# A change to a kernel

A Trainium2 kernel in raw Bass. Each change is traced through the code before it is run; then its result is given, and at the end why.

## The inputs

From the reference program:

~~~python
D_MODEL = 1024
BATCH = 1
SEQ = 1024
DEPTH = 1
DEC_BATCH = 8
DEC_SEQ = 16
PAST_LEN = 256
CHUNK = 64
Q_BLOCK = 128
RET_HEADS = 8
RET_HD = 64
FOX_HEADS = 8
FOX_HD = 64
D_RET = RET_HEADS * RET_HD
D_FOX = FOX_HEADS * FOX_HD
D_MIX = D_RET + D_FOX
IN_COLS = 4 * D_RET + 3 * D_FOX + FOX_HEADS
SPLITS = [D_RET, 2 * D_RET, 3 * D_RET, 4 * D_RET, 4 * D_RET + D_FOX, 4 * D_RET + 2 * D_FOX, 4 * D_RET + 3 * D_FOX]
ROPE_BASE = 10000.0
N_KEYS = 128
N_EXPERTS = N_KEYS * N_KEYS
PEER_HEADS = 8
PEER_DKEY = 256
PEER_HALF = PEER_DKEY // 2
PEER_TOPK = 16
PEER_BLOCK = 128
EPS = 1e-6
kernel_name = 'retention_fox_peer_streaming_step'
F32 = jnp.float32
_drawn_inputs = setup_inputs
def setup_inputs(seed: int = 0) -> dict:
    key = jax.random.key(seed)
    ks = jax.random.split(key, 20)
    nrm = jax.random.normal
    return {
        'x_prompt': nrm(ks[0], (BATCH, SEQ, D_MODEL), F32),
        'x_sample': nrm(ks[1], (DEC_BATCH, DEC_SEQ, D_MODEL), F32),
        'cache_fox_k': nrm(ks[2], (DEPTH, DEC_BATCH, PAST_LEN, FOX_HEADS, FOX_HD), F32),
        'cache_fox_v': nrm(ks[3], (DEPTH, DEC_BATCH, PAST_LEN, FOX_HEADS, FOX_HD), F32),
        'cache_fox_logf': jax.nn.log_sigmoid(2.0 + nrm(ks[4], (DEPTH, DEC_BATCH, PAST_LEN, FOX_HEADS), F32)),
        'state_ret': 0.5 * nrm(ks[5], (DEPTH, DEC_BATCH, RET_HEADS, RET_HD, RET_HD), F32),
        'norm1_g': 1.0 + 0.02 * nrm(ks[6], (DEPTH, D_MODEL), F32),
        'w_in': nrm(ks[7], (DEPTH, D_MODEL, IN_COLS), F32) * (D_MODEL ** -0.5),
        'b_f': 2.0 + 0.5 * nrm(ks[8], (DEPTH, FOX_HEADS), F32),
        'fox_qn_g': 1.0 + 0.02 * nrm(ks[9], (DEPTH, FOX_HEADS, FOX_HD), F32),
        'fox_kn_g': 1.0 + 0.02 * nrm(ks[10], (DEPTH, FOX_HEADS, FOX_HD), F32),
        'ret_out_g': 1.0 + 0.02 * nrm(ks[11], (DEPTH, RET_HEADS, RET_HD), F32),
        'fox_out_g': 1.0 + 0.02 * nrm(ks[12], (DEPTH, FOX_HEADS, FOX_HD), F32),
        'w_out': nrm(ks[13], (DEPTH, D_MIX, D_MODEL), F32) * (D_MIX ** -0.5),
        'norm2_g': 1.0 + 0.02 * nrm(ks[14], (DEPTH, D_MODEL), F32),
        'peer_wq': nrm(ks[15], (DEPTH, D_MODEL, PEER_HEADS * PEER_DKEY), F32) * (D_MODEL ** -0.5),
        'peer_keys': nrm(ks[16], (DEPTH, 2, PEER_HEADS, N_KEYS, PEER_HALF), F32) * (PEER_HALF ** -0.5),
        'peer_u': nrm(ks[17], (DEPTH, N_EXPERTS, D_MODEL), F32) * (D_MODEL ** -0.5),
        'peer_v': nrm(ks[18], (DEPTH, N_EXPERTS, D_MODEL), F32) * (PEER_HEADS ** -0.5),
    }
def setup_inputs(seed=0):
    import zlib
    import numpy as np
    out = dict(_drawn_inputs(seed))
    spreads = {}
    factors = {'fox_qn_g': 3.387,
     'fox_kn_g': 2.723,
     'ret_out_g': 12.222,
     'fox_out_g': 7.645,
     'norm2_g': 7.889}
    for name, (base, spread) in spreads.items():
        noise = np.random.default_rng([zlib.crc32(name.encode()), seed]).standard_normal(out[name].shape)
        drawn = base * np.exp(spread * noise) if base else spread * noise
        out[name] = __import__('jax').numpy.asarray(drawn.astype(out[name].dtype))
    for name, factor in factors.items():
        out[name] = (out[name] * factor).astype(out[name].dtype)
    return out
~~~

## The kernel

This version passes the check below. Parts that the changes do not touch are left out, as marked.

~~~python
import math
import numpy as np
import concourse.bass as bass
from concourse import mybir
from contextlib import ExitStack
F32 = mybir.dt.float32
BF16 = mybir.dt.bfloat16
U32 = mybir.dt.uint32
I32 = mybir.dt.int32
ALU = mybir.AluOpType
ACT = mybir.ActivationFunctionType
AX = mybir.AxisListType
P = 128
D = 1024
KC = D // P
NP_TOK, NB, NS, PAST = 1024, 8, 16, 256
TILES = (NP_TOK + NB * NS) // P
PT = NP_TOK // P
ST = PT
NH, HD = 8, 64
GW = NH * HD
# ... lines 22 to 24 left out
TOPK, NKEY, PH = 16, 128, 8
GELU_C = 2.0 * math.sqrt(2.0 / math.pi)
def emit(nc, a):
    ctx = ExitStack()
    with ctx:
# ... lines 30 to 33 left out
        Hreg = flat("Hreg", KC * P * TILES)
        Wreg = flat("Wreg", 2 * KC * GW)
        Rreg = flat("Rreg", 4 * TILES * GW)
        mixo = sb("mixo", [P, TILES, 2 * GW])
        Xreg = flat("Xreg", 4384)
        hT = Hreg[:, :].rearrange("p (k n) -> p k n", k=KC)
        wbuf = Wreg[:, :].rearrange("p (s k c) -> p s k c", s=2, k=KC)
        quarter = TILES * GW
# ... lines 42 to 45 left out
        ident = sb("ident", [P, P])
# ... lines 47 to 59 left out
        nhalf = sb("nhalf", [P, NH])
        gain_fox = sb("gain_fox", [P, GW])
        grow = sb("grow", [P, D])
        bfb = sb("bfb", [P, NH])
        ffw = sb("ffw", [P, KC, NH])
        lgf = sb("lgf", [P, TILES, NH])
        lgfT = Hreg[0:NH, 7040:7040 + TILES * P]
        small = sb("small", [P, 64])
        def bc(ap, shape):
            return ap.to_broadcast(shape)
# ... lines 70 to 81 left out
                def sem(name):
                    used.append(nc.alloc_semaphore(f"{name}_{len(phases)}"))
                    return used[-1]
# ... lines 85 to 87 left out
                body(block, sem, ps)
        def phase_norm(block, sem, ps):
            const_in = sem("const_in")
# ... lines 91 to 97 stand in the diff
            tp = [ps(f"tp{i}", [P, 4, P]) for i in range(4)]
            masks = Xreg[:, 4 * D:4 * D + P + NS]
            loads = [(ident, a["c_ident"]), (causal, a["c_causal"]), (masks, a["c_masks"]), (cosn, a["c_cos"]), (nsin, a["c_nsin"]), (psin, a["c_psin"]),
                     (dec, a["c_dec"]), (sdec, a["c_sdec"]), (bind, a["c_bind"]), (iota, a["c_iota"])]
            grows = [(gain_fq, a["fox_qn_g"]), (gain_fk, a["fox_kn_g"]), (gain_ret, a["ret_out_g"]),
                     (gain_fox[:, :], a["fox_out_g"])]
# ... lines 104 to 108 left out
            def _(sp):
                for t in range(TILES):
# ... lines 111 to 116 stand in the diff
                    act.dma_start(dst[tuple(slice(None) for _ in dst.shape)], src).then_inc(const_in, 16)
                for dst, g in grows:
# ... lines 119 to 124 left out
                def evacuate(t):
                    act.wait_ge(tr_done, t + 1)
                    nc.scalar.copy(hT[:, 0:4, t * P:(t + 1) * P], tp[2 * (t % 2)][:, :, :]).then_inc(ev_done, 1)
                for t in range(TILES):
                    act.wait_ge(x_in[t % 2], 16 * (t // 2 + 1))
                    nc.scalar.activation(junk, xt[:, t % 2, :], ACT.Square,
                                         accum_out=small[:, t:t + 1]).then_inc(sq_done, 1)
                    act.wait_ge(sq_done, t + 1)
# ... lines 133 to 136 left out
            def _(pool):
                nc.gpsimd.memset(nhalf[:, :], -0.5).then_inc(pool_step, 1)
                pool.wait_ge(pool_step, 1)
                for t in range(TILES):
                    pool.wait_ge(sq_done, t + 1)
                    nc.gpsimd.tensor_scalar(small[:, 16 + t:17 + t], small[:, t:t + 1], 1.0 / D, EPS,
                                            ALU.mult, ALU.add).then_inc(pool_step, 1)
                    pool.wait_ge(pool_step, t + 2)
                    nc.gpsimd.tensor_tensor(small[:, 32 + t:33 + t], small[:, 16 + t:17 + t], nhalf[:, 0:1],
                                            ALU.pow).then_inc(rs_done, 1)
            @block.vector
            def _(dve):
# ... lines 149 to 152 left out
                for t in range(TILES + 1):
                    if t < TILES:
                        dve.wait_ge(rs_done, t + 1)
                        if t >= 2:
                            dve.wait_ge(tr_done, t - 1)
                        nc.vector.scalar_tensor_tensor(out=xs[:, t % 2, :], in0=xt[:, t % 2, :],
                                                       scalar=small[:, 32 + t:33 + t], in1=grow1,
                                                       op0=ALU.mult, op1=ALU.mult).then_inc(xs_done, 1)
                    if t >= 1:
                        dve.wait_ge(tr_done, t)
                        nc.vector.tensor_copy(hT[:, 4:8, (t - 1) * P:t * P],
                                              tp[2 * ((t - 1) % 2) + 1][:, :, :]).then_inc(ev2_done, 1)
            @block.tensor
            def _(pe):
                pe.wait_ge(const_in, n_const)
                for t in range(TILES):
# ... lines 169 to 172 left out
                    for k in range(KC):
                        last = nc.tensor.transpose(tp[2 * (t % 2) + k // 4][:, k % 4, :],
                                                   xs[:, t % 2, k * P:(k + 1) * P], ident[:, :])
                    last.then_inc(tr_done, 1)
        RQ, RK, RV, RG, FQ, FK, FV = range(7)
        def projection(groups):
            def body(block, sem, ps):
                steps = [(g, t) for g in groups for t in range(TILES)]
                turned = [n for n, (g, _) in enumerate(steps) if g in (RQ, RK, FQ, FK)]
# ... lines 182 to 184 left out
                w_in = [sem(f"w_in{i}") for i in range(2)]
# ... lines 186 to 189 left out
                with_ff = FV in groups
                if with_ff:
                    sq_done, ss_done, rs_done = sem("sq_done"), sem("ss_done"), sem("rs_done")
# ... lines 193 to 199 stand in the diff
                ffpt = ps("ffpt", [NH, 2, 512])
                tmp = Xreg[:, 0:8 * GW].rearrange("p (s c) -> p s c", s=8)
                ffx = Xreg[:, 8 * GW:8 * GW + 4 * TILES * NH].rearrange("p (s t h) -> p s t h", s=4, t=TILES)
                def heads(ap):
                    return ap.rearrange("p (h d) -> p h d", h=NH)
                @block.sync
                def _(sp):
# ... lines 207 to 212 stand in the diff
                                     .rearrange("(k p) c -> p k c", p=P)).then_inc(w_in[gi % 2], 16)
                    outs = 0
                    for n, (g, t) in enumerate(steps):
                        if g == FK:
                            sp.wait_ge(rot_done, order[n] + 1)
                            src, dk = kn[:, t, :], "new_fox_k"
                        elif g == FV:
                            sp.wait_ge(v_done, t + 1)
                            src, dk = vn[:, t, :], "new_fox_v"
                        else:
                            continue
                        dst = a[dk + "_p"][0, 0, t * P:(t + 1) * P].rearrange("n h d -> n (h d)") if t < PT else \
                            a[dk + "_s"][0].rearrange("b n h d -> (b n) (h d)")
                        sp.dma_start(dst, src).then_inc(out_done, 16)
# ... lines 227 to 237 left out
                def _(pe):
                    def turn(n):
# ... lines 240 to 244 left out
                        src = tmp[:, 6 + m % 2, :] if g in (RQ, FQ) else kn[:, t, :]
                        for r in range(PAIRS):
                            last = nc.tensor.transpose(tp[m % 2][:, r, :], src[:, r * P:(r + 1) * P], ident[:, :])
# ... lines 248 to 262 stand in the diff
                            last = nc.tensor.matmul(z[n % 3][:, :], hT[:, k, t * P:(t + 1) * P],
                                                    wbuf[:, gi % 2, k, :], start=(k == 0), stop=(k == KC - 1))
# ... lines 265 to 273 left out
                    if with_ff:
                        pe.wait_ge(ff_log, 1)
                        for t in range(TILES):
                            if t == PT:
                                pe.wait_ge(ffT, 1)
                            last = nc.tensor.transpose(ffpt[:, (t // 4) % 2, (t % 4) * P:(t % 4 + 1) * P],
                                                       lgf[:, t, :], ident[:, :])
# ... lines 281 to 283 left out
                def _(act):
                    def evacuate(n):
                        m = order[n]
                        g, t = steps[n]
                        act.wait_ge(tr_done, m + 1)
# ... lines 289 to 294 stand in the diff
                        nc.scalar.activation(ffx[:, 2], ffx[:, 1], ACT.Exp, scale=-1.0).then_inc(ff_exp, 1)
                        act.wait_ge(ff_e1, 1)
                        nc.scalar.activation(ffx[:, 1], ffx[:, 3], ACT.Ln).then_inc(ff_ln, 1)
                    for n, (g, t) in enumerate(steps):
                        if g in (RV, FV):
                            act.wait_ge(z_done, n + 1)
                            nc.scalar.copy(vn[:, t, :], z[n % 3][:, :]).then_inc(z_free[n % 3], 1)
                            act.wait_ge(z_free[n % 3], n // 3 + 1)
                            act.sem_inc(v_done, 1)
                        if g in (FQ, FK):
                            m = norder[n]
                            act.wait_ge(z_done, n + 1)
                            if m >= 2:
                                act.wait_ge(ss_done, m - 1)
                            nc.scalar.activation(tmp[:, m % 2, :], z[n % 3][:, :], ACT.Square).then_inc(sq_done, 1)
                        if g == RG:
                            m = norder[n]
                            if m >= 2:
                                act.wait_ge(ss_done, m - 1)
                            nc.scalar.activation(tmp[:, m % 2, :], mixo[:, t, 0:GW], ACT.Square).then_inc(sq_done, 1)
# ... lines 315 to 317 left out
                            nc.scalar.activation(tmp[:, 2 + m % 2, :], z[n % 3][:, :], ACT.Exp,
                                                 scale=-1.0).then_inc(gate_exp, 1)
# ... lines 320 to 324 left out
                    if with_ff:
                        act.wait_ge(tr_done, len(order) + 1)
                        nc.scalar.copy(lgfT[:, 0:NP_TOK], ffpt[:, :, :].rearrange("h a n -> h (a n)")).then_inc(ffT, 1)
# ... lines 328 to 330 left out
                def _(pool):
                    steps_done = 0
                    for m, n in enumerate(normed):
                        g, t = steps[n]
                        o = 8 * (m % 2)
                        pool.wait_ge(ss_done, m + 1)
                        nc.gpsimd.tensor_scalar(small[:, 16 + o:24 + o], small[:, o:o + 8], 1.0 / HD, EPS,
                                                ALU.mult, ALU.add).then_inc(pool_step, 1)
                        steps_done += 1
                        pool.wait_ge(pool_step, steps_done)
                        ins = nc.gpsimd.tensor_tensor(small[:, 32 + o:40 + o], small[:, 16 + o:24 + o],
                                                      nhalf[:, :], ALU.pow)
                        if g == FQ:
                            ins.then_inc(pool_step, 1)
                            steps_done += 1
                            pool.wait_ge(pool_step, steps_done)
                            ins = nc.gpsimd.tensor_scalar(small[:, 32 + o:40 + o], small[:, 32 + o:40 + o],
                                                          -(HD ** -0.5), None, ALU.mult)
                        ins.then_inc(rs_done, 1)
                @block.vector
                def _(dve):
# ... lines 352 to 356 left out
                    if with_ff:
                        dve.wait_ge(ff_done, 1)
                        nc.vector.tensor_tensor(ffx[:, 0], ffp[:, :, :], bc(bfb[:, :].unsqueeze(1), [P, TILES, NH]),
                                                ALU.add).then_inc(ff_z, 1)
# ... lines 361 to 579 left out
        def phase_fox(block, sem, ps):
# ... lines 581 to 612 left out
            kt_mm, kt_ev, ss_done, smin, sexp, spn = (sem(x) for x in ("kt_mm", "kt_ev", "ss_done", "smin", "sexp", "spn"))
# ... lines 614 to 789 left out
            def _(dve):
# ... lines 791 to 805 left out
                for n in range(NSTEP + 3):
# ... lines 807 to 829 left out
                    if n >= 3:
# ... lines 831 to 834 left out
                        nc.vector.tensor_scalar(mixo[:, i, GW + h * HD:GW + (h + 1) * HD], ov[:, :],
                                                mn[:, m % 4, 2:3], None, ALU.mult).then_inc(norm_done, 1)
                for b in range(NB):
                    dve.wait_ge(ss_done, b + 1)
                    nc.vector.tensor_reduce(mn[:, 0, 0:1], sp_[1][:, 0:272], AX.X, ALU.min).then_inc(smin, 1)
# ... lines 840 to 844 left out
                    nc.vector.tensor_scalar(pns, pn, mn[:, 0, 2:3], None, ALU.mult).then_inc(spn, 1)
# ... lines 846 to 851 left out
        wout = Wreg[:, :].rearrange("p (k c) -> p k c", k=KC)
        NSEG = 2 * PH
        wq = Rreg[:, 0:KC * 2048].rearrange("p (k c) -> p k c", k=KC)
        keysT = Rreg[:, 16384:18432].rearrange("p (s n) -> p s n", s=NSEG)
        def phase_peer(block, sem, ps):
            NU = NV = 8
            NI, ND = 4, 4
            xns, xcur, xb = (Hreg[:, i * D:(i + 1) * D] for i in (0, 1, 3))
            xT = Hreg[:, 4096:5120].rearrange("p (k n) -> p k n", k=KC)
            qTs = Hreg[:, 5120:7168].rearrange("p (s n) -> p s n", s=NSEG)
# ... lines 862 to 880 left out
            cand = Xreg[:, X0 + 1808:X0 + 3856].rearrange("p (h n) -> p h n", h=PH)
# ... lines 882 to 884 left out
            diag = sb("diag", [P, ND, P])
            tp = ps("btp", [P, 8, P])
# ... lines 887 to 899 stand in the diff
            xsq, xrs, xn_done = sem("xsq"), sem("xrs"), sem("xn_done")
            x1_out, xn_out = [sem("x1_out0"), sem("x1_out1")], [sem("xn_out0"), sem("xn_out1")]
            u_in = [sem(f"u_in{i}") for i in range(NU)]
            v_in = [sem(f"v_in{i}") for i in range(NV)]
# ... lines 904 to 910 stand in the diff
            RLINKS, ELINKS = 22, 6
            u_tab, v_tab = a["peer_u"][0], a["peer_v"][0]
# ... lines 913 to 917 left out
            def wait(engine, semaphore, value):
                if isinstance(value, int):
                    engine.wait_ge(semaphore, value)
                else:
                    after(engine, semaphore, value)
            @block.sync
            def _(sp):
                def load_route(t):
                    wait(sp, R["xt_mm"], t)
                    wait(sp, xcopy, t)
                    sp.dma_start(xns, a["xn"][bass.ds(t, 1)].rearrange("a p d -> (a p) d")).then_inc(R["xn_in"], 16)
                def store(t):
                    wait(sp, y_out, t + 1)
                    dst = a["y_sample"].rearrange("b t d -> (b t) d") if isinstance(t, int) and t == ST else \
                        a["y_prompt"][0, bass.ds(t * P, P), :]
                    sp.dma_start(dst, xb).then_inc(out_done, 16)
# ... lines 934 to 940 stand in the diff
                             .rearrange("p a c -> p (a c)")).then_inc(g2_in, 16)
                for k in range(KC):
                    sp.dma_start(wq[:, k, :], a["peer_wq"][0, k * P:(k + 1) * P, :]).then_inc(wq_in, 16)
                sp.dma_start(keysT, a["keys_t"]).then_inc(wq_in, 16)
                for t in range(TILES):
                    sp.wait_ge(x1_done, t + 1)
                    sp.dma_start(a["x1"][t], xt[t % 2]).then_inc(x1_out[t % 2], 16)
                    sp.wait_ge(xn_done, t + 1)
                    sp.dma_start(a["xn"][t], xn[t]).then_inc(xn_out[t % 2], 16)
                    if t + 2 < TILES:
                        sp.wait_ge(x1_out[t % 2], 16 * (t // 2 + 1))
                        src = a["x_prompt"][0, (t + 2) * P:(t + 3) * P, :] if t + 2 < PT else \
                            a["x_sample"].rearrange("b t d -> (b t) d")
                        sp.dma_start(xt[t % 2], src).then_inc(x_in[t % 2], 16)
                    if t == 0:
                        sp.wait_ge(xn_out[0], 16)
                        sp.wait_ge(x1_out[0], 16)
                        sp.dma_start(xns, a["xn"][0]).then_inc(R["xn_in"], 16)
# ... lines 959 to 974 left out
            def _(pool):
                def load_numbers(t, h):
                    g = t * PH + h
                    if h == 0:
                        wait(pool, R["route_done"], t + 1)
                    if not (isinstance(g, int) and g < NI):
                        wait(pool, v_used, (g - NI + 1) * TOPK)
                    nc.gpsimd.tensor_copy(islot[:, h % NI, :],
                                          idx2[:, bass.ds((t % 2) * P + h * TOPK, TOPK)]).then_inc(idx_done, 1)
                    wait(pool, idx_done, g + 1)
                def gather_u(t, h, i):
                    g = t * PH + h
                    if not (isinstance(g, int) and g == 0 and i < NU):
                        wait(pool, u_used, g * TOPK + i - NU + 1)
# ... lines 989 to 991 left out
                def gather_v(t, h, i):
                    g = t * PH + h
                    if not (isinstance(g, int) and g == 0 and i < NV):
                        wait(pool, v_used, g * TOPK + i - NV + 1)
# ... lines 996 to 1008 left out
                def rsqrt(out, tmp, ssq, scale, half, done):
                    nc.gpsimd.tensor_scalar(tmp, ssq, scale, EPS, ALU.mult, ALU.add).then_inc(pstep, 1)
                    steps_done[0] += 1
# ... lines 1012 to 1025 stand in the diff
                turns(pool, lambda t: turn(t, first=True), turn, turn)
                for i in range(TOPK):
                    gather_v(TILES - 1, PH - 1, i)
            @block.scalar
            def _(act):
                def evacuate_x(t):
# ... lines 1032 to 1040 stand in the diff
                def gate_exp(t):
                    wait(act, R["csub"], t + 1)
                    nc.scalar.activation(ef, ef, ACT.Exp).then_inc(R["gexp"], 1)
                def gelu_exp(t, h):
                    wait(act, gel1, t * PH + h + 1)
                    nc.scalar.activation(g2[:, :], g1[:, :], ACT.Exp, scale=-1.0).then_inc(gel2, 1)
                def diagonals(t, h):
                    g = t * PH + h
                    wait(act, gw_done, g + 1)
                    for i in range(TOPK):
                        if not (isinstance(g, int) and g == 0 and i < ND):
                            wait(act, v_used, g * TOPK + i - ND + 1)
                        nc.scalar.activation(diag[:, i % ND, :], ident[:, :], ACT.Copy,
                                             scale=gw[:, h % 2, i:i + 1]).then_inc(diag_done, 1)
                def turn(t, first=False, last=False):
                    for h in range(PH):
# ... lines 1057 to 1059 left out
                            diagonals(t - 1, PH - 1)
                        gelu_exp(t, h)
                        if not last:
# ... lines 1063 to 1070 stand in the diff
                            elif h == 6:
                                gate_exp(t + 1)
                def square(t):
                    act.wait_ge(x1_done, t + 1)
                    if t >= 1:
# ... lines 1076 to 1124 stand in the diff
                                                    start=True, stop=True)
                        last.then_inc(R["s_mm"], 1)
                def add_v(t, h):
# ... lines 1128 to 1138 left out
                def turn(t, first=False, last=False):
                    for h in range(PH):
                        if h:
                            add_v(t, h - 1)
                        elif not first:
# ... lines 1144 to 1153 stand in the diff
                    pe.wait_ge(mix_done, t + 1)
                    if t >= 1:
                        pe.wait_ge(ev_a, t)
                        pe.wait_ge(ev_v, t)
                    for k in range(KC):
# ... lines 1159 to 1186 stand in the diff
                pe.wait_ge(x1_done, TILES)
                turns(pe, lambda t: turn(t, first=True), turn, lambda t: turn(t, last=True))
                add_v(TILES - 1, PH - 1)
            @block.vector
            def _(dve):
                def dot(t, h, between):
                    g = t * PH + h
                    for i in range(TOPK):
                        if i in between:
                            between[i]()
                        wait(dve, u_in[i % NU], 32 * g + 16 * (i // NU) + 16)
                        nc.vector.scalar_tensor_tensor(out=junk, in0=ub[:, i % NU, :], scalar=1.0, in1=xcur,
                                                       op0=ALU.mult, op1=ALU.mult,
                                                       accum_out=dots[:, h % 2, i:i + 1]).then_inc(u_used, 1)
                        wait(dve, u_used, g * TOPK + i + 1)
                def weights(t, h):
# ... lines 1203 to 1205 left out
                    def link(ins):
                        k[0] += 1
                        ins.then_inc(elink, 1)
                        wait(dve, elink, ELINKS * g + k[0])
# ... lines 1210 to 1213 left out
                    wait(dve, gel2, g + 1)
# ... lines 1215 to 1217 left out
                    if not (isinstance(g, int) and g < 2):
                        wait(dve, diag_done, (g - 1) * TOPK)
                    nc.vector.tensor_tensor(gw[:, h % 2, :], g1[:, :],
                                            gate2[:, bass.ds((t % 2) * P + h * TOPK, TOPK)],
                                            ALU.mult).then_inc(gw_done, 1)
                    assert k[0] == ELINKS
                def finish(t):
                    wait(dve, v_used, (t + 1) * P)
                    wait(dve, xb_in, 16 * t + 16)
                    nc.vector.tensor_tensor(xb, yp[:, :], xb, ALU.add).then_inc(y_out, 1)
                rcount = [0]
                def rlink(t, ins):
                    rcount[0] += 1
                    ins.then_inc(R["rlink"], 1)
                    wait(dve, R["rlink"], RLINKS * t + rcount[0])
                def keep_x(t):
                    wait(dve, R["xn_in"], 16 * t + 16)
                    nc.vector.tensor_copy(xcur, xns).then_inc(xcopy, 1)
                    wait(dve, xcopy, t + 1)
                def top_keys(t, part):
                    if part == 0:
                        wait(dve, R["s_ev"], 4 * t + 4)
                        for s in range(NSEG):
                            last = nc.vector.max(vals[:, s, 0:8], sc[:, s, :])
                        rlink(t, last)
                        for s in range(NSEG):
                            nc.vector.max_index(idx[:, s, 0:8], vals[:, s, 0:8], sc[:, s, :])
                            last = nc.vector.match_replace(sc2[:, s, :], vals[:, s, 0:8], sc[:, s, :], -3e38)
                        rlink(t, last)
                    else:
                        for s in range(NSEG):
                            last = nc.vector.max(vals[:, s, 8:16], sc2[:, s, :])
                        rlink(t, last)
                        for s in range(NSEG):
                            last = nc.vector.max_index(idx[:, s, 8:16], vals[:, s, 8:16], sc2[:, s, :])
                        rlink(t, last)
                def top_sums(t, part):
                    cand2 = sc2.rearrange("p (h a) n -> p h (a n)", a=2)
                    if part == 0:
                        v4 = vals.rearrange("p (h a) n -> p h a n", a=2)
                        nc.vector.tensor_copy(fidx, idx)
                        rlink(t, nc.vector.tensor_tensor(cand.rearrange("p h (i j) -> p h i j", i=TOPK),
                                                         bc(v4[:, :, 0, :].unsqueeze(3), [P, PH, TOPK, TOPK]),
                                                         bc(v4[:, :, 1, :].unsqueeze(2), [P, PH, TOPK, TOPK]),
                                                         ALU.add))
                        for h in range(PH):
                            last = nc.vector.max(cval[:, h, 0:8], cand[:, h, :])
                        rlink(t, last)
                    elif part == 1:
                        for h in range(PH):
                            nc.vector.max_index(ci[:, h, 0:8], cval[:, h, 0:8], cand[:, h, :])
                            last = nc.vector.match_replace(cand2[:, h, :], cval[:, h, 0:8], cand[:, h, :], -3e38)
                        rlink(t, last)
                        for h in range(PH):
                            last = nc.vector.max(cval[:, h, 8:16], cand2[:, h, :])
                        rlink(t, last)
                    else:
                        for h in range(PH):
                            last = nc.vector.max_index(ci[:, h, 8:16], cval[:, h, 8:16], cand2[:, h, :])
                        rlink(t, last)
                        cflat = ci.rearrange("p h n -> p (h n)")
                        rlink(t, nc.vector.tensor_scalar(cia, cflat, 4, None, ALU.logical_shift_right))
                        rlink(t, nc.vector.tensor_copy(cif[:, 0, :], cia))
                        rlink(t, nc.vector.tensor_scalar(cia, cflat, 15, None, ALU.bitwise_and))
                        rlink(t, nc.vector.tensor_copy(cif[:, 1, :], cia))
                def pick(t, half):
                    f4 = fidx.rearrange("p (h a) n -> p h a n", a=2)
                    oh = sc.rearrange("p s n -> p (s n)").rearrange("p (k j) -> p k j", j=TOPK)
                    rlink(t, nc.vector.tensor_tensor(oh, bc(cif[:, half, :].unsqueeze(2), [P, P, TOPK]),
                                                     bc(iota[:, :].unsqueeze(1), [P, P, TOPK]), ALU.is_equal))
                    oh4 = oh.rearrange("p (h k) j -> p h k j", h=PH)
                    rlink(t, nc.vector.tensor_tensor(oh4, oh4, bc(f4[:, :, half, :].unsqueeze(2), [P, PH, TOPK, TOPK]),
                                                     ALU.mult))
                    rlink(t, nc.vector.tensor_reduce(sel[:, half, :], oh, AX.X, ALU.add))
                def winners(t):
                    nc.vector.scalar_tensor_tensor(out=idx2[:, bass.ds((t % 2) * P, P)], in0=sel[:, 0, :],
                                                   scalar=float(NKEY), in1=sel[:, 1, :], op0=ALU.mult, op1=ALU.add)
                    nc.vector.tensor_tensor(ef, cval, bc(cval[:, :, 0:1], [P, PH, TOPK]), ALU.subtract
                                            ).then_inc(R["csub"], 1)
                    wait(dve, R["gexp"], t + 1)
                    rlink(t, nc.vector.tensor_reduce(ssum[:, 0:8], ef, AX.X, ALU.add))
                    rlink(t, nc.vector.reciprocal(small[:, 48:56], ssum[:, 0:8]))
                    rlink(t, nc.vector.tensor_tensor(
                        gate2[:, bass.ds((t % 2) * P, P)].rearrange("p (h n) -> p h n", h=PH),
                        ef, bc(small[:, 48:56].unsqueeze(2), [P, PH, TOPK]), ALU.mult))
                    assert rcount[0] == RLINKS, rcount[0]
                    rcount[0] = 0
                    dve.sem_inc(R["route_done"], 1)
                def turn(t, first=False, last=False):
                    keep_x(t)
                    half = TOPK // 2
                    route = {} if last else {
                        (4, half): lambda: top_keys(t + 1, 0), (5, 0): lambda: top_keys(t + 1, 1),
                        (5, half): lambda: top_sums(t + 1, 0), (6, 0): lambda: top_sums(t + 1, 1),
                        (6, half): lambda: top_sums(t + 1, 2), (7, 0): lambda: pick(t + 1, 0),
                        (7, half): lambda: (pick(t + 1, 1), winners(t + 1))}
                    if not first:
                        route[(1, half // 2)] = lambda: finish(t - 1)
                    for h in range(PH):
                        dot(t, h, {i: f for (hh, i), f in route.items() if hh == h})
# ... lines 1318 to 1337 stand in the diff
                    if t >= 2:
                        m = t - 2
                        dve.wait_ge(y_mm, m + 1)
                        dve.wait_ge(x_in[m % 2], 16 * (m // 2 + 1))
                        for c in range(2):
                            last = nc.vector.tensor_tensor(xt[m % 2][:, 512 * c:512 * c + 512], oy[m % 2][c],
                                                           xt[m % 2][:, 512 * c:512 * c + 512], ALU.add)
                        last.then_inc(x1_done, 1)
                        dve.wait_ge(xrs, m + 1)
                        if m == 0:
# ... lines 1348 to 1355 stand in the diff
        program(phase_norm)
        program(projection([RQ, RK, RV]))
# ... lines 1358 to 1408 left out
def kernel(**inputs):
# ... lines 1410 to 1426 left out
    a["xn"] = nc.dram_tensor("xn_scratch", (TILES, P, D), F32, kind="Internal").ap()
# ... lines 1428 to 1431 left out
~~~

## The check

Each version is built for the chip and then run in the instruction-level simulator with its race detector on. The run must end, and the outputs must be finite and agree with the reference within bounds. A version can fail by a data race, a semaphore race, a deadlock, NaN or inf, wrong values, a read of memory that it has not written, or a refusal by the build. The simulator fills memory that was never written with NaN and refuses most reads of bytes that still belong to an earlier tile.

## Change 1, to the kernel above

~~~diff
--- before.py
+++ after.py
@@ -91,7 +91,7 @@
             x_in = [sem(f"x_in{i}") for i in range(2)]
             sq_done, rs_done, xs_done = sem("sq_done"), sem("rs_done"), sem("xs_done")
             tr_done, ev_done, ev2_done = sem("tr_done"), sem("ev_done"), sem("ev2_done")
-            pool_step = sem("pool_step")
+            pool_step, w_ahead = sem("pool_step"), sem("w_ahead")
             xt = Xreg[:, 0:2 * D].rearrange("p (s d) -> p s d", s=2)
             xs = Xreg[:, 2 * D:4 * D].rearrange("p (s d) -> p s d", s=2)
             junk = Rreg[:, 0:D]
@@ -111,6 +111,10 @@
                     if t >= 2:
                         sp.wait_ge(xs_done, t - 1)
                     sp.dma_start(xt[:, t % 2, :], x_rows(t)).then_inc(x_in[t % 2], 16)
+                for g in (RQ, RK):
+                    sp.dma_start(wbuf[:, g], a["w_in"][0, :, g * GW:(g + 1) * GW]
+                                 .rearrange("(k p) c -> p k c", p=P)).then_inc(w_ahead, 16)
+                sp.wait_ge(w_ahead, 32)
             @block.scalar
             def _(act):
                 for dst, src in loads:
@@ -193,7 +197,8 @@
                     pool_step, gate_exp, out_done = sem("pool_step"), sem("gate_exp"), sem("out_done")
                     ff_in, ff_done, ff_z, ff_abs = sem("ff_in"), sem("ff_done"), sem("ff_z"), sem("ff_abs")
                     ff_exp, ff_e1, ff_ln, ff_log = sem("ff_exp"), sem("ff_e1"), sem("ff_ln"), sem("ff_log")
-                    ffT = sem("ffT")
+                    ffT, ff_row, ff_cp = sem("ffT"), sem("ff_row"), sem("ff_cp")
+                    ffr = Rreg[0:NH, quarter:quarter + TILES * P]
                 z = [ps(f"z{i}", [P, GW]) for i in range(3)]
                 tp = [ps(f"ztp{i}", [P, 4, P]) for i in range(2)]
                 ffp = ps("ffp", [P, TILES, NH])
@@ -207,6 +212,8 @@
                     if with_ff:
                         sp.dma_start(ffw[:, :, :], a["c_wff"]).then_inc(ff_in, 16)
                     for gi, g in enumerate(groups):
+                        if g in (RQ, RK):
+                            continue
                         if gi >= 2:
                             sp.wait_ge(w_used, gi - 1)
                         sp.dma_start(wbuf[:, gi % 2], a["w_in"][0, :, g * GW:(g + 1) * GW]
@@ -248,15 +255,21 @@
                         last.then_inc(tr_done, 1)
                     if with_ff:
                         pe.wait_ge(ff_in, 16)
+                        for c in range(3):
+                            w = min(512, TILES * P - 512 * c)
+                            for k in range(KC):
+                                last = nc.tensor.matmul(z[c][0:NH, 0:w], ffw[:, k, :], hT[:, k, 512 * c:512 * c + w],
+                                                        start=(k == 0), stop=(k == KC - 1))
+                            last.then_inc(ff_row, 1)
+                        pe.wait_ge(ff_cp, 3)
                         for t in range(TILES):
-                            for k in range(KC):
-                                last = nc.tensor.matmul(ffp[:, t, :], hT[:, k, t * P:(t + 1) * P], ffw[:, k, :],
-                                                        start=(k == 0), stop=(k == KC - 1))
+                            last = nc.tensor.transpose(ffp[:, t, :], ffr[:, t * P:(t + 1) * P], ident[0:NH, 0:NH])
                         last.then_inc(ff_done, 1)
                     for n, (g, t) in enumerate(steps):
                         gi = n // TILES
-                        if t == 0:
-                            pe.wait_ge(w_in[gi % 2], 16 * (gi // 2 + 1))
+                        if t == 0 and g not in (RQ, RK):
+                            pe.wait_ge(w_in[gi % 2], 16 * len([x for x in groups[gi % 2:gi + 1:2]
+                                                               if x not in (RQ, RK)]))
                         if n >= 3:
                             pe.wait_ge(z_free[n % 3], n // 3)
                         for k in range(KC):
@@ -289,6 +302,10 @@
                         dst = qT if g in (RQ, FQ) else kT
                         nc.scalar.copy(dst[:, :, t * P:(t + 1) * P], tp[m % 2][:, :, :]).then_inc(ev_done, 1)
                     if with_ff:
+                        for c in range(3):
+                            w = min(512, TILES * P - 512 * c)
+                            act.wait_ge(ff_row, c + 1)
+                            nc.scalar.copy(ffr[:, 512 * c:512 * c + w], z[c][0:NH, 0:w]).then_inc(ff_cp, 1)
                         act.wait_ge(ff_z, 1)
                         nc.scalar.activation(ffx[:, 1], ffx[:, 0], ACT.Abs).then_inc(ff_abs, 1)
                         act.wait_ge(ff_abs, 1)
@@ -887,13 +904,16 @@
             qp = [ps(f"qp{i}", [P, 4, P]) for i in range(2)]
             spp = [ps(f"spp{i}", [P, 4, P]) for i in range(2)] + qp
             yp = ps("yp", [P, D])
+            qflat = [b[:, :, :].rearrange("p a b -> p (a b)") for b in qp]
+            qsb = cand.rearrange("p h n -> p (h n)")[:, 0:1024].rearrange("p (s c) -> p s c", s=2)
+            QUERY_STEPS = [[("q", 0), ("q", 1), ("t", 0)], [("q", 2), ("t", 1), ("q", 3), ("t", 2), ("t", 3)]]
             xt = [Hreg[:, (1 + i) * D:(2 + i) * D] for i in range(2)]
             mT = [mixo[:, t, :].rearrange("p (k n) -> p k n", k=KC) for t in range(TILES)]
             xn = [mixo[:, t, :] for t in range(TILES)]
             sq = diag[:, :, :].rearrange("p a b -> p (a b)")
             oy = [[yp[:, 0:512], yp[:, 512:1024]],
                   [spp[i][:, :, :].rearrange("p a b -> p (a b)") for i in range(2)]]
-            w_in, x_in, wq_in = sem("w_in"), [sem("x_in0"), sem("x_in1")], sem("wq_in")
+            w_in, x_in, wq_in = [sem(f"w_in{k}") for k in range(KC)], [sem("x_in0"), sem("x_in1")], sem("wq_in")
             sq_done, ss_done, rs_done, mix_done = sem("sq_done"), sem("ss_done"), sem("rs_done"), sem("mix_done")
             t_mm, ev_a, ev_v, y_mm, x1_done = sem("t_mm"), sem("ev_a"), sem("ev_v"), sem("y_mm"), sem("x1_done")
             pstep, vlink, g2_in = sem("pstep"), sem("vlink"), sem("g2_in")
@@ -904,7 +924,7 @@
             u_used, v_used, idx_done = sem("u_used"), sem("v_used"), sem("idx_done")
             gel1, gel2, gw_done, diag_done, elink = (sem(x) for x in ("gel1", "gel2", "gw_done", "diag_done", "elink"))
             xcopy, y_out, xb_in, out_done = sem("xcopy"), sem("y_out"), sem("xb_in"), sem("out_done")
-            names = ("xn_in", "xt_mm", "xt_ev", "q_mm", "q_ev", "s_mm", "s_ev",
+            names = ("xn_in", "xt_mm", "xt_ev", "q_mm", "q_cp", "qt_mm", "q_ev", "s_mm", "s_ev",
                      "csub", "gexp", "rlink", "route_done")
             R = {n: sem("r_" + n) for n in names}
             ROUTE0 = 2
@@ -934,7 +954,8 @@
                     wait(sp, out_done, 16 * t + 16)
                 def load_final(t):
                     sp.dma_start(xb, a["x1"][bass.ds(t, 1)].rearrange("a p d -> (a p) d")).then_inc(xb_in, 16)
-                sp.dma_start(wout, a["w_out"][0].rearrange("(k p) c -> p k c", p=P)).then_inc(w_in, 16)
+                for k in range(KC):
+                    sp.dma_start(wout[:, k, :], a["w_out"][0, k * P:(k + 1) * P, :]).then_inc(w_in[k], 16)
                 for t in range(2):
                     sp.dma_start(xt[t], a["x_prompt"][0, t * P:(t + 1) * P, :]).then_inc(x_in[t], 16)
                 sp.dma_start(grow[:, :], a["norm2_g"].partition_broadcast(P)
@@ -1012,14 +1033,15 @@
                     pool.wait_ge(pstep, steps_done[0])
                     nc.gpsimd.tensor_tensor(out, tmp, half, ALU.pow).then_inc(done, 1)
                 for t in range(TILES + 2):
-                    if t < TILES:
-                        o = 8 * (t % 2)
-                        pool.wait_ge(ss_done, t + 1)
-                        rsqrt(small[:, 32 + o:40 + o], small[:, 16 + o:24 + o], small[:, o:o + 8], 1.0 / HD,
-                              nhalf[:, :], rs_done)
                     if t >= 2:
                         pool.wait_ge(xsq, t - 1)
                         rsqrt(small[:, 60:61], small[:, 58:59], small[:, 56:57], 1.0 / D, nhalf[:, 0:1], xrs)
+                    for m in (2 * t, 2 * t + 1):
+                        if m < TILES:
+                            o = 8 * (m % 2)
+                            pool.wait_ge(ss_done, m + 1)
+                            rsqrt(small[:, 32 + o:40 + o], small[:, 16 + o:24 + o], small[:, o:o + 8], 1.0 / HD,
+                                  nhalf[:, :], rs_done)
                 pool.wait_ge(y_mm, TILES)
                 for i in range(2):
                     pool.wait_ge(xn_out[i], 16 * (5 - i))
@@ -1032,9 +1054,15 @@
                     wait(act, R["xt_mm"], t + 1)
                     nc.scalar.copy(xT[:, 0:4, :], tp[:, 0:4, :])
                     nc.scalar.copy(xT[:, 4:8, :], tp[:, 4:8, :]).then_inc(R["xt_ev"], 1)
+                def copy_q(t, b):
+                    wait(act, R["q_mm"], 4 * t + b + 1)
+                    nc.scalar.copy(qsb[:, b % 2, :], qflat[b % 2]).then_inc(R["q_cp"], 1)
                 def evacuate_q(t, b):
-                    wait(act, R["q_mm"], 4 * t + b + 1)
-                    nc.scalar.copy(qTs[:, 4 * b:4 * b + 4, :], qp[b % 2][:, :, :]).then_inc(R["q_ev"], 1)
+                    wait(act, R["qt_mm"], 4 * t + b + 1)
+                    nc.scalar.copy(qTs[:, 4 * b:4 * b + 4, :], spp[b % 2][:, :, :]).then_inc(R["q_ev"], 1)
+                def move_q(t, part):
+                    for f, b in QUERY_STEPS[part]:
+                        (copy_q if f == "q" else evacuate_q)(t, b)
                 def evacuate_s(t, b):
                     wait(act, R["s_mm"], 4 * t + b + 1)
                     nc.scalar.copy(sc[:, 4 * b:4 * b + 4, :], spp[b][:, :, :]).then_inc(R["s_ev"], 1)
@@ -1063,8 +1091,7 @@
                             if h == 0:
                                 evacuate_x(t + 1)
                             elif h in (1, 2):
-                                evacuate_q(t + 1, 2 * h - 2)
-                                evacuate_q(t + 1, 2 * h - 1)
+                                move_q(t + 1, h - 1)
                             elif h == 3:
                                 for b in range(4):
                                     evacuate_s(t + 1, b)
@@ -1076,49 +1103,57 @@
                         act.wait_ge(xrs, t)
                     nc.scalar.activation(xn[t], xt[t % 2], ACT.Square, accum_out=small[:, 56:57]).then_inc(xsq, 1)
                 for t in range(TILES + 2):
-                    if t < TILES:
-                        if t >= 1:
-                            act.wait_ge(ss_done, t)
-                        nc.scalar.activation(sq, mixo[:, t, GW:], ACT.Square).then_inc(sq_done, 1)
                     if 1 <= t <= TILES:
                         act.wait_ge(t_mm, t)
                         nc.scalar.copy(mT[t - 1][:, 0:4, :], tp[:, 0:4, :]).then_inc(ev_a, 1)
                     if t == ROUTE0 + 1:
                         evacuate_x(0)
-                    if t in (ROUTE0 + 3, ROUTE0 + 4):
-                        evacuate_q(0, 2 * (t - ROUTE0 - 3))
-                        evacuate_q(0, 2 * (t - ROUTE0 - 3) + 1)
-                    if t == ROUTE0 + 5:
+                    if t == ROUTE0 + 3:
+                        move_q(0, 0)
+                        move_q(0, 1)
                         for b in range(4):
                             evacuate_s(0, b)
+                    if t == TILES + 1:
+                        gate_exp(0)
                     if t >= 2:
                         square(t - 2)
-                gate_exp(0)
+                    for m in (2 * t, 2 * t + 1):
+                        if m < TILES:
+                            if m >= 1:
+                                act.wait_ge(ss_done, m)
+                            nc.scalar.activation(sq, mixo[:, m, GW:], ACT.Square).then_inc(sq_done, 1)
                 turns(act, lambda t: turn(t, first=True), turn, lambda t: turn(t, last=True))
                 diagonals(TILES - 1, PH - 1)
             @block.tensor
             def _(pe):
-                def turn_x(t):
-                    pe.wait_ge(R["xn_in"], 16 * t + 16)
+                def turn_x(t, src=xns):
                     for k in range(KC):
-                        last = nc.tensor.transpose(tp[:, k, :], xns[:, k * P:(k + 1) * P], ident[:, :])
+                        last = nc.tensor.transpose(tp[:, k, :], src[:, k * P:(k + 1) * P], ident[:, :])
                     last.then_inc(R["xt_mm"], 1)
-                def queries(t, b):
+                def query(t, b):
                     if b == 0:
                         pe.wait_ge(R["xt_ev"], t + 1)
                     if b >= 2:
-                        pe.wait_ge(R["q_ev"], 4 * t + b - 1)
+                        pe.wait_ge(R["q_cp"], 4 * t + b - 1)
                     elif not (isinstance(t, int) and t == 0):
                         pe.wait_ge(R["s_ev"], 4 * t)
+                    for k in range(KC):
+                        last = nc.tensor.matmul(qflat[b % 2], xT[:, k, :], wq[:, k, 512 * b:512 * b + 512],
+                                                start=(k == 0), stop=(k == KC - 1))
+                    last.then_inc(R["q_mm"], 1)
+                def turn_q(t, b):
+                    pe.wait_ge(R["q_cp"], 4 * t + b + 1)
+                    if b >= 2:
+                        pe.wait_ge(R["q_ev"], 4 * t + b - 1)
                     for i in range(4):
-                        s = 4 * b + i
-                        for k in range(KC):
-                            last = nc.tensor.matmul(qp[b % 2][:, i, :], wq[:, k, s * P:(s + 1) * P], xT[:, k, :],
-                                                    start=(k == 0), stop=(k == KC - 1))
-                    last.then_inc(R["q_mm"], 1)
+                        last = nc.tensor.transpose(spp[b % 2][:, i, :], qsb[:, b % 2, i * P:(i + 1) * P], ident[:, :])
+                    last.then_inc(R["qt_mm"], 1)
+                def queries(t, part):
+                    for f, b in QUERY_STEPS[part]:
+                        (query if f == "q" else turn_q)(t, b)
                 def key_scores(t):
+                    pe.wait_ge(R["q_ev"], 4 * t + 4)
                     for b in range(4):
-                        pe.wait_ge(R["q_ev"], 4 * t + b + 1)
                         for i in range(4):
                             s = 4 * b + i
                             last = nc.tensor.matmul(spp[b][:, i, :], qTs[:, s, :], keysT[:, s, :],
@@ -1144,10 +1179,10 @@
                             add_v(t - 1, PH - 1)
                         if not last:
                             if h == 0:
+                                pe.wait_ge(R["xn_in"], 16 * t + 32)
                                 turn_x(t + 1)
                             elif h in (1, 2):
-                                queries(t + 1, 2 * h - 2)
-                                queries(t + 1, 2 * h - 1)
+                                queries(t + 1, h - 1)
                             elif h == 3:
                                 key_scores(t + 1)
                 def turn_mix(t):
@@ -1159,28 +1194,28 @@
                         last = nc.tensor.transpose(tp[:, k, :], mixo[:, t, k * P:(k + 1) * P], ident[:, :])
                     last.then_inc(t_mm, 1)
                 turn_mix(0)
-                pe.wait_ge(w_in, 16)
                 for t in range(TILES):
                     pe.wait_ge(ev_a, t + 1)
                     pe.wait_ge(ev_v, t + 1)
                     if t == ROUTE0:
-                        turn_x(0)
+                        pe.wait_ge(xn_done, 1)
+                        turn_x(0, xn[0])
                         pe.wait_ge(R["xt_ev"], 1)
                     if t + 1 < TILES:
                         turn_mix(t + 1)
                     if t == ROUTE0 + 1:
                         pe.wait_ge(wq_in, 16 * (KC + 1))
-                    if t in (ROUTE0 + 1, ROUTE0 + 2):
-                        queries(0, 2 * (t - ROUTE0 - 1))
-                        queries(0, 2 * (t - ROUTE0 - 1) + 1)
-                    if t == ROUTE0 + 3:
                         pe.wait_ge(x1_done, t - 1)
+                        queries(0, 0)
+                        queries(0, 1)
                         key_scores(0)
                         pe.wait_ge(R["s_ev"], 4)
                     if t >= 2:
                         pe.wait_ge(x1_done, t - 1)
                     for c in range(2):
                         for k in range(KC):
+                            if t == 0 and c == 0:
+                                pe.wait_ge(w_in[k], 16)
                             last = nc.tensor.matmul(oy[t % 2][c], mT[t][:, k, :], wout[:, k, 512 * c:512 * c + 512],
                                                     start=(k == 0), stop=(k == KC - 1))
                     last.then_inc(y_mm, 1)
@@ -1318,20 +1353,21 @@
                         weights(t, h)
                 def heads(ap):
                     return ap.rearrange("p (h d) -> p h d", h=NH)
-                route0 = {6: lambda: (top_keys(0, 0), top_keys(0, 1)), 7: lambda: (top_sums(0, 0), top_sums(0, 1)),
-                          8: lambda: (top_sums(0, 2), pick(0, 0)), 9: lambda: pick(0, 1), 10: lambda: winners(0)}
+                def normalise(t):
+                    o = 8 * (t % 2)
+                    dve.wait_ge(sq_done, t + 1)
+                    nc.vector.tensor_reduce(small[:, o:o + 8], heads(sq), AX.X, ALU.add).then_inc(ss_done, 1)
+                    dve.wait_ge(rs_done, t + 1)
+                    nc.vector.tensor_tensor(heads(mixo[:, t, GW:]), heads(mixo[:, t, GW:]),
+                                            bc(small[:, 32 + o:40 + o].unsqueeze(2), [P, NH, HD]),
+                                            ALU.mult).then_inc(vlink, 1)
+                    dve.wait_ge(vlink, t + 1)
+                    nc.vector.tensor_tensor(mixo[:, t, GW:], mixo[:, t, GW:], gain_fox[:, :],
+                                            ALU.mult).then_inc(mix_done, 1)
+                route0 = {5: lambda: top_keys(0, 0), 6: lambda: (top_keys(0, 1), top_sums(0, 0)),
+                          7: lambda: (top_sums(0, 1), top_sums(0, 2)), 8: lambda: pick(0, 0),
+                          9: lambda: (pick(0, 1), winners(0))}
                 for t in range(TILES + 2):
-                    if t < TILES:
-                        o = 8 * (t % 2)
-                        dve.wait_ge(sq_done, t + 1)
-                        nc.vector.tensor_reduce(small[:, o:o + 8], heads(sq), AX.X, ALU.add).then_inc(ss_done, 1)
-                        dve.wait_ge(rs_done, t + 1)
-                        nc.vector.tensor_tensor(heads(mixo[:, t, GW:]), heads(mixo[:, t, GW:]),
-                                                bc(small[:, 32 + o:40 + o].unsqueeze(2), [P, NH, HD]),
-                                                ALU.mult).then_inc(vlink, 1)
-                        dve.wait_ge(vlink, t + 1)
-                        nc.vector.tensor_tensor(mixo[:, t, GW:], mixo[:, t, GW:], gain_fox[:, :],
-                                                ALU.mult).then_inc(mix_done, 1)
                     if 1 <= t <= TILES:
                         dve.wait_ge(t_mm, t)
                         nc.vector.tensor_copy(mT[t - 1][:, 4:8, :], tp[:, 4:8, :]).then_inc(ev_v, 1)
@@ -1348,8 +1384,12 @@
                             dve.wait_ge(g2_in, 16)
                         nc.vector.scalar_tensor_tensor(out=xn[m], in0=xt[m % 2], scalar=small[:, 60:61],
                                                        in1=grow[:, :], op0=ALU.mult, op1=ALU.mult).then_inc(xn_done, 1)
+                    for m in (2 * t, 2 * t + 1):
+                        if m < TILES:
+                            normalise(m)
                     if t in route0:
                         route0[t]()
+                dve.wait_ge(xn_done, TILES)
                 dve.wait_ge(x1_out[0], 16 * 5)
                 turns(dve, lambda t: turn(t, first=True), turn, lambda t: turn(t, last=True))
                 finish(TILES - 1)
~~~

### Trace

1. Hunks in order.
- Norm: new `w_ahead`. SP loads `wbuf[:, 0]` and `wbuf[:, 1]` and waits for 32.
- Projection: `ff_row`, `ff_cp` and `ffr` are new. SP skips RQ and RK. The forget-gate product runs as rows into `z[0..2]`, is copied to `ffr`, and is transposed into `ffp`. The `w_in` wait counts change.
- Peer setup: `qflat`, `qsb` (over `cand`), `QUERY_STEPS`, eight `w_in`, plus `q_cp` and `qt_mm`.
- `w_out` is loaded per k. Pool, ACT and DVE normalise two tiles per trip, after the x1 work.
- Queries become matmul, copy, transpose, copy. `turn_x(0)` reads `xn[0]`. The route-0 steps move earlier, and `gate_exp(0)` moves to trip `TILES + 1`.

2. Early weights. `wbuf[:, g]` is [128, 8, 512], slot 0 for RQ and slot 1 for RK, matching `gi % 2` in `projection([RQ, RK, RV])`. `sp.wait_ge(w_ahead, 32)` is the full total of two DMAs, so neither can still be landing. RV has gi = 2. SP waits `w_used` 1 and increments `w_in[0]` to 16, and PE computes `groups[0:3:2]` = [RQ, RV], filtered to one, so it waits for 16. In a later projection without RQ and RK the filter removes nothing and the count is gi // 2 + 1, as before.

3. Forget-gate rows. Widths are 512, 512 and 128. `z[c][0:NH, 0:w]` fits one bank each; the stationary operand is [128, 8] and the moving one [128, 512]. ACT waits `ff_row` c + 1 and copies; PE waits `ff_cp` 3, then transposes [8, 128] against `ident[0:NH, 0:NH]` into `ffp[:, t, :]`, [128, 8]. Could step n = 0 overwrite `z[0]` while ACT reads it? The `ff_cp` 3 wait comes earlier on PE. Is there a cycle with `ff_z`? ACT copies before it waits on `ff_z`, and DVE needs only `ff_done`.

4. Does `ffr` clobber live bytes? It lies at columns 4608 to 5760 of `Rreg`, in the second quarter. Which tensor owns that quarter is in left-out lines. The printed writers of turned or evacuated data wait on `tr_done` or `z_done`, which PE raises after the `ffr` transposes, and the Trainium skill states that matmuls complete in program order. Nothing printed shows live input there.

5. PSUM in peer: `tp` 2 banks, `qp` 2, new `spp` 2, `yp` 2, so 8, unchanged. `query` gives tokens × 512 columns, `xT.T @ wq`, filling a bank. Four 128-wide transposes turn it into the old `qTs` layout for s = 4b + i.

6. Query handshake, tile 0. PE: q0, q1, then t0 after `q_cp` 1; q2 after `q_cp` 1; t1 after 2; q3 after 2; t2 after `q_cp` 3 and `q_ev` 1; t3 after `q_cp` 4 and `q_ev` 2. ACT: c0, c1, e0 (`qt_mm` 1), c2, e1 (`qt_mm` 2), c3, e2, e3.
- Could c2 overwrite `qsb[0]` under t0? e0 has already waited for `qt_mm` 1. For c3, e1 has waited for `qt_mm` 2.
- `key_scores` waits `q_ev` 4, so both `spp` banks are read out; the `qp` banks were read before t3, by `q_cp` 4.
- For a later tile, q0 waits `s_ev` 4t, covering `qp` and `spp`.

7. `qsb` against `cand`. DVE reads `cand` for tile t during turn t − 1. ACT writes `qsb` for t + 1 in turn t after `gelu_exp(t, 1)`, whose `gel1` comes from later DVE work. DVE writes `cand` again only after `s_ev` 4t + 8, behind the transposes that read `qsb`. No overlap.

8. Prologue, trips 0 to 2. ACT squares 0 and 1; DVE and Pool answer; `mix_done` reaches 2. Trip 1 adds tiles 2 and 3. In trip 2, ACT evacuates tile 1, squares x1 tile 0 and then does 4 and 5; Pool takes `xsq` 1 first and then 4 and 5; DVE has the same order. Single `sq`: ACT waits `ss_done` m before writing again. The alternating `small` columns are reused only after DVE consumed them, since reduce m + 2 follows multiply m and its `vlink` wait.

9. Trips 2 to 5. PE t = 2 needs `ev_a` 3 (ACT trip 3) and `xn_done` 1 (DVE trip 2), and runs `turn_x(0, xn[0])`; ACT trip 3 runs `evacuate_x(0)`. PE t = 3 needs `ev_a` 4 (ACT trip 4), runs `turn_mix(4)`, waits for x1 tile 1 and starts the queries. Would ACT block too early? Its `move_q` sits at `ROUTE0 + 3` = 5, after `ev_a` 5, which needs only `turn_mix(4)`. PE then waits `s_ev` 4, supplied in that same ACT trip, before `square(3)`. Do query transposes hit an unread `oy[1]`? `x1_done` 2 means tile 1's sums were read; tile 3's output is written after `s_ev` 4.

10. Last trips. DVE trip 5 runs `top_keys`; trip 9 runs `winners(0)`, raising `csub` and waiting for `gexp`. ACT trip 9 has finished `square(7)`, and trip 10 starts with `gate_exp(0)`, so DVE goes on to tile 8 before ACT's `square(8)` needs it. The route calls are the same set, so `RLINKS` stays 22. `xcur` aliases `xt[0]`: `x1_out[0]` 80 and the new `xn_done` 9 wait cover its readers.

11. Steady turns. PE now waits for ACT inside h = 1, through `q_cp`. ACT reaches that copy after `diagonals(t, 0)` and `gelu_exp(t, 1)`, which need DVE's dot for h = 1 and hence gathers. PE ran `add_v(t, 0)` before the queries. The trailing `gather_v(TILES - 1, PH - 1, i)` shows the v gathers lag by one head, so none needs PE's next head. h = 2 is alike. No printed cycle.

12. Remaining. `w_in[k]` is awaited before each k at t = 0, c = 0, so all eight chunks have landed for later use. `xns` for tile 0 is still loaded for `keep_x`, and `16 * t + 32` equals the old count for t + 1. `xn[0]` stays intact: Pool leaves its prologue only past `y_mm` 9, after PE's `turn_x(0)`.

13. No fault follows from the printed lines. The riskiest new access is `qsb` over `cand`, closed by e0 and e1 waiting on `qt_mm` before the reuse and by `s_ev` before DVE's next write. The remaining doubt is the left-out owner of the `ffr` quarter. The forecast is a pass.

Verdict before the run: it passes the check (chance of passing: 83 in 100).

### Result

The version passed the check.

## Why change 1 passed

A near version failed with a data race:

~~~text
RaceCondition: Single-core race (core 0)
WRITE(Hreg) without proper synchronization with prior op READ(Hreg) which is DVE instruction #818, but this WRITE is only synchronized with DVE instructions through #817.
[cut]
~~~

From that version to this one:

~~~diff
--- before.py
+++ after.py
@@ -1390,4 +1390,5 @@
                     if t in route0:
                         route0[t]()
+                dve.wait_ge(xn_done, TILES)
                 dve.wait_ge(x1_out[0], 16 * 5)
                 turns(dve, lambda t: turn(t, first=True), turn, lambda t: turn(t, last=True))
~~~

The weak point is the hand-over from the prologue to `keep_x(0)`. `xcur` is `Hreg[:, D:2 * D]`, the same bytes as `xt[0]`. In trip 10 the last `scalar_tensor_tensor` (m = 8) reads `xt[0]`; then `keep_x` writes `xcur` by `tensor_copy`, also on DVE. The old kernel put `winners(0)` at trip 10, and its `rlink` waits on later DVE instructions stood between the two. Change 1 moves `winners(0)` to trip 9, so apart from the added `xn_done` line nothing printed waits for that last read.

`dve.wait_ge(xn_done, TILES)` closes it: `xn_done` reaches 9 only when that instruction completes. `dve.wait_ge(x1_out[0], 16 * 5)` covers the DMA reads of `xt[0]`, not the DVE read, and `xn_in` tells only that `xns` landed.

The near version lacks exactly the `xn_done` line. Its message reports a `WRITE(Hreg)` against DVE read #818, synchronized only through #817. It does not name the writing instruction, but the printed order and the one-line repair point to `keep_x(0)` against the m = 8 `scalar_tensor_tensor`: the DVE compute instruction just before that read is the second add of m = 8, whose `x1_done` leads to the `x1_out[0]` wait.

The deciding rule comes from the message: a write to bytes that an earlier compute instruction of the same engine reads needs a wait or an explicit drain, program order alone not counting. The Trainium skill calls the VectorE queue strict FIFO, and warns of same-engine read-after-write; it shows no failure for this write-after-read, so harm on a chip is not run.

The trace in hindsight. The forecast was right. Step 10 decided it: "the new xn_done 9 wait cover its readers", though it gives the alias one sentence and misses that moving `winners(0)` removed the old protection. Step 13 misplaces the risk in "The riskiest new access is `qsb` over `cand`": the near run failed in `Hreg`, and the line that mattered is the `xn_done` wait. Step 5 is false in "new `spp` 2": the `spp` line is unchanged context; its total of 8 banks holds. The pass settles step 4's doubt over the `ffr` quarter for the checker. Steps 4 and 11 rested on left-out lines: the quarter's owner, and the order of gathers and diagonals within a turn.

To carry over. When work is moved earlier on an engine, list the waits that went with it and check whether a later write to aliased bytes on that same engine relied on them, even against that engine's own earlier read.
